# A change to a kernel

A Trainium2 kernel in Tile for eight cores. Each change is traced through the code before it is run; then its result is given, and at the end why.

## The inputs

From the reference program:

~~~python
D_MODEL = 2048
BATCH = 1
SEQ = 256
DEPTH = 1
POOL_WIDTH = D_MODEL // 2
POOL_WINDOWS = (2, 4, 8, 16)
POOL_GROUP = POOL_WIDTH // len(POOL_WINDOWS)
LRU_WIDTH = D_MODEL // 2
LRU_HEADS = 8
LRU_HEAD_DIM = LRU_WIDTH // LRU_HEADS
CONV_WIDTH = 4
LRU_C = 8.0
MIX_WIDTH = POOL_WIDTH + LRU_WIDTH
IN_PROJ_WIDTH = POOL_WIDTH + 2 * LRU_WIDTH
PEER_HEADS = 8
PEER_N_KEYS = 128
PEER_N_EXPERTS = PEER_N_KEYS * PEER_N_KEYS
PEER_D_KEY = 256
PEER_HALF = PEER_D_KEY // 2
PEER_TOPK = 16
PEER_CHUNK = 128
EPS = 1e-6
CHUNK = 64
Q_BLOCK = 128
SB_HEADS = 8
SB_HEAD_DIM = 128
D_SB = SB_HEADS * SB_HEAD_DIM
D_CONV = D_MODEL // 2
CONV_WIDTH_2 = 31
D_FF = 4 * D_MODEL
IN_SPLITS = (D_SB, D_SB, D_SB, D_CONV, D_CONV, D_MODEL, D_MODEL)
D_IN = sum(IN_SPLITS)
_drawn_inputs = setup_float32
def setup_float32(seed=0):
    out = dict(first_inputs(seed))
    for name, value in second_inputs(seed + 1).items():
        if name != "x":
            out[name + "_2"] = value
    return out
def setup_float32(seed=0):
    import zlib
    import numpy as np
    out = dict(_drawn_inputs(seed))
    spreads = {}
    factors = {'pool_b': 3.428,
     'gate_a_b': 22.026,
     'gate_x_b': 21.4,
     'g_pre_mix_2': 3.081,
     'g_conv_ln_2': 46.533,
     'b_conv_ln_2': 44.447,
     'g_post_mix_2': 10.321,
     'g_pre_mlp_2': 32.573,
     'g_post_mlp_2': 62.31,
     'b_in_2': 4.02,
     'b_dw_2': 5.443}
    for name, (base, spread) in spreads.items():
        noise = np.random.default_rng([zlib.crc32(name.encode()), seed]).standard_normal(out[name].shape)
        drawn = base * np.exp(spread * noise) if base else spread * noise
        out[name] = __import__('jax').numpy.asarray(drawn.astype(out[name].dtype))
    for name, factor in factors.items():
        out[name] = (out[name] * factor).astype(out[name].dtype)
    return out
def setup_inputs():
    return {k: jnp.asarray(v).astype(jnp.bfloat16) for k, v in setup_float32(0).items()}
~~~

## The kernel

This version passes the check below.

~~~python
import numpy as np
import ml_dtypes
from concourse import mybir
import concourse.bass as bass
from concourse.kernels.custom_comms import mesh
AX = ("core_a", "core_b", "hbm")
PAIR = ("core_a", "core_b")
RG = [list(range(8))]
ACT = mybir.ActivationFunctionType
ALU = mybir.AluOpType
BF = mybir.dt.bfloat16
F32 = mybir.dt.float32
HF = mybir.dt.float16
U32 = mybir.dt.uint32
D = 2048
S = 256
EPS = 1e-6
def input_shard_spec():
    return {
        "pool_w": (None, PAIR, None, "hbm"),
        "pool_b": (None, PAIR, "hbm"),
        "pool_scale": (None, AX),
        "conv_w": (None, None, AX),
        "conv_b": (None, AX),
        "gate_a_w": (None, AX, None, None),
        "gate_a_b": (None, AX, None),
        "gate_x_w": (None, AX, None, None),
        "gate_x_b": (None, AX, None),
        "lru_lambda": (None, AX),
        "peer_wq": (None, None, AX),
        "peer_keys1": (None, AX, None, None),
        "peer_keys2": (None, AX, None, None),
        "peer_u": (None, AX, None),
        "peer_v": (None, AX, None),
        "w_dw_2": (None, None, AX),
        "b_dw_2": (None, AX),
        "g_conv_ln_2": (None, AX),
        "b_conv_ln_2": (None, AX),
        "w_sb_out_2": (None, None, AX),
        "w_conv_out_2": (None, None, AX),
        "w_o_2": (None, AX, None),
        "w_up_2": (None, None, AX),
        "w_down_2": (None, AX, None),
    }
def _const_pack():
    p = np.arange(128)[:, None]
    f = np.arange(128)[None, :]
    ident = (p == f).astype(np.float32)
    iota = np.broadcast_to(f, (128, 128)).astype(np.float32)
    lt = (p < f).astype(np.float32)
    gt = (p > f).astype(np.float32)
    return np.concatenate([ident, iota, lt, gt], axis=1).astype(ml_dtypes.bfloat16)
def _pool_pack():
    out = np.zeros((8, 256, 256), np.float32)
    s0 = np.arange(256)[:, None]
    s1 = np.arange(256)[None, :]
    for c in range(8):
        w = 2 << (c // 2)
        m = ((s1 - s0) >= 0) & ((s1 - s0) < w)
        out[c] = m / np.minimum(s1 + 1, w) - (s0 == s1)
    return out.astype(np.float16)
def kernel(tc, ins, outs):
    nc = tc.nc
    out = outs[0]
    cpack = nc.inline_tensor(_const_pack(), name="cpack")
    ppack = nc.inline_tensor(_pool_pack(), name="ppack")
    pid = nc.sync.partition_id()
    def bc(ap, dim, n):
        a = ap.unsqueeze(dim)
        shp = list(a.shape)
        shp[dim] = n
        return a.to_broadcast(shp)
    from contextlib import ExitStack
    with ExitStack() as ctx:
        wp = ctx.enter_context(tc.tile_pool(name="wp", bufs=1))
        kp = ctx.enter_context(tc.tile_pool(name="kp", bufs=1))
        xp = ctx.enter_context(tc.tile_pool(name="xp", bufs=2))
        psp = ctx.enter_context(tc.tile_pool(name="psp", bufs=4, space=bass.MemoryType.PSUM))
        pst = ctx.enter_context(tc.tile_pool(name="pst", bufs=3, space=bass.MemoryType.PSUM))
        pss = ctx.enter_context(tc.tile_pool(name="pss", bufs=1, space=bass.MemoryType.PSUM))
        def wu(shape, dt=BF):
            return wp.tile(shape, dt, name="wu", tag="wu", bufs=17)
        def wv2(shape, dt=BF):
            return wp.tile(shape, dt, name="wv", tag="wv", bufs=15)
        def wx(shape, dt=BF):
            return wp.tile(shape, dt, name="wx", tag="wx", bufs=4)
        def b8(shape, dt=BF):
            return kp.tile(shape, dt, name="b8", tag="b8", bufs=6)
        class Arena:
            def __init__(self):
                self.t, self.o = None, 2048
            def __call__(self, shape, dt=F32):
                n = int(np.prod(shape[1:]))
                w = n if dt == F32 else (n + 1) // 2
                if self.o + w > 2048:
                    self.t, self.o = b8([128, 2048], F32), 0
                v = self.t[0:shape[0], self.o:self.o + w]
                self.o += w
                if dt != F32:
                    v = v.bitcast(dt)
                if len(shape) == 3:
                    v = v.rearrange("p (a b) -> p a b", a=shape[1])
                return v
        def kt(shape, dt=BF, name="k"):
            return kp.tile(shape, dt, name=name)
        def mm_ps(shape=(128, 512), dt=F32):
            return psp.tile(list(shape), dt, name="mm", tag="mm")
        def tr_ps(shape, dt=BF):
            return pst.tile(list(shape), dt, name="tr", tag="tr")
        def sm_ps(shape, dt=F32):
            return pss.tile(list(shape), dt, name="sm", tag="sm")
        NOSYNC = mybir.DependencyInfo(mybir.DependencyClass.NoSync, mybir.DependencyReason.DATA)
        SYNC = mybir.DependencyInfo(mybir.DependencyClass.Sync, mybir.DependencyReason.DATA)
        last = {}
        def pin(i):
            e = str(i.ins.engine)
            if e in last:
                tc.add_manual_dep(i.ins, last[e], NOSYNC, reason="order")
            last[e] = i.ins.name
            return i
        def mmul(*a, **k):
            return pin(nc.tensor.matmul(*a, **k))
        def tpose(*a, **k):
            return pin(nc.tensor.transpose(*a, **k))
        def act(*a, **k):
            return pin(nc.scalar.activation(*a, **k))
        def acopy(*a, **k):
            return pin(nc.scalar.copy(*a, **k))
        def table(name):
            pin(nc.scalar.preload_act_table_set(name))
        NLE, EXPT, GELU = "natural_log_exp_and_others", "exp_and_others", "gelu_apprx_tanh_and_others"
        flip = [0]
        def evac(o, i):
            flip[0] ^= 1
            if flip[0]:
                nc.vector.tensor_copy(o, i)
            else:
                acopy(o, i)
        wq_hist = []
        wlim = [1 << 30]
        gate = [None]
        def wdma(o, i):
            ins_ = pin(nc.sync.dma_start(out=o, in_=i))
            n = int(np.prod(o.shape[1:])) * 2
            tot = 0
            for prev, pn in reversed(wq_hist):
                if tot + pn > wlim[0]:
                    tc.add_manual_dep(ins_.ins, prev.ins.name, SYNC, reason="throttle")
                    break
                tot += pn
            if gate[0] is not None:
                tc.add_manual_dep(ins_.ins, gate[0], SYNC, reason="gate")
            wq_hist.append((ins_, n))
            return ins_
        xn = [wx([128, D]) for t in range(2)]
        for t in range(2):
            nc.sync.dma_start(out=xn[t][:], in_=ins["x"][0, t * 128:(t + 1) * 128, :])
        stG = kt([16, 128], name="stG")
        nc.scalar.dma_start(out=stG[:], in_=ins["norm1_g"].rearrange("l (k p) -> (l k) p", p=128))
        table(NLE)
        cst = kt([128, 512], name="cst")
        nc.scalar.dma_start(out=cst[:], in_=cpack[:, :])
        ident = cst[:, 0:128]
        iota = cst[:, 128:256]
        mlt = cst[:, 256:384]
        identh = kt([128, 128], HF, name="identh")
        nc.vector.tensor_copy(identh[:], ident)
        onesb = kt([128, 128], name="onesb")
        nc.vector.memset(onesb[:], 1.0)
        epst = kt([128, 1], F32, name="epst")
        nc.vector.memset(epst[:], EPS)
        stA = kt([22, 128], name="stA")
        row = 0
        def ld(src, n):
            nonlocal row
            nc.gpsimd.dma_start(out=stA[row:row + n, :], in_=src)
            r = row
            row += n
            return r
        r_cw = ld(ins["conv_w"].rearrange("l k p -> (l k) p"), 4)
        r_cb = ld(ins["conv_b"][:, :], 1)
        r_ga = ld(ins["gate_a_b"].rearrange("l g p -> (l g) p"), 1)
        r_gx = ld(ins["gate_x_b"].rearrange("l g p -> (l g) p"), 1)
        r_lm = ld(ins["lru_lambda"][:, :], 1)
        r_pb = ld(ins["pool_b"].rearrange("l g p -> (l g) p"), 1)
        r_psc = ld(ins["pool_scale"][:, :], 1)
        r_bdw = ld(ins["b_dw_2"][:, :], 1)
        r_gln = ld(ins["g_conv_ln_2"][:, :], 1)
        r_bln = ld(ins["b_conv_ln_2"][:, :], 1)
        r_bin = row
        gpid = nc.gpsimd.partition_id()
        ld(ins["b_in_2"][:, 0:5120].rearrange("l (j n) -> (l j) n", n=1024)[:, bass.ds(gpid * 128, 128)], 5)
        for j in range(2):
            ld(ins["b_in_2"][:, bass.ds(gpid * 256 + 5120 + 2048 * j, 256)].rearrange("l (k p) -> (l k) p", p=128), 2)
        gaw = kt([128, 2, 128], name="gaw")
        nc.gpsimd.dma_start(out=gaw[:, 0, :], in_=ins["gate_a_w"][0, 0, :, :])
        nc.gpsimd.dma_start(out=gaw[:, 1, :], in_=ins["gate_x_w"][0, 0, :, :])
        pA = kt([128, 2, 256], HF, name="pA")
        nc.gpsimd.dma_start(out=pA[:], in_=ppack.rearrange("c (t p) s -> p (c t) s", p=128)[:, bass.ds(gpid * 2, 2), :])
        plw = kt([128, 2, 128], name="plw")
        nc.gpsimd.dma_start(out=plw[:], in_=ins["pool_w"].rearrange("l g (t p) j -> p (l g t) j", p=128))
        xo = wx([32, D])
        nc.gpsimd.dma_start(out=xo[:], in_=ins["x"].rearrange("b s d -> (b s) d")[bass.ds(gpid * 32, 32), :])
        stB = kt([127, 128], name="stB")
        for j, nm in enumerate(["norm2_g", "norm_f_g", "g_pre_mix_2", "g_post_mix_2", "g_pre_mlp_2", "g_post_mlp_2"]):
            src = ins[nm]
            src = src.rearrange("(k p) -> k p", p=128) if len(src.shape) == 1 else src.rearrange("l (k p) -> (l k) p", p=128)
            nc.gpsimd.dma_start(out=stB[16 * j:16 * j + 16, :], in_=src)
        nc.gpsimd.dma_start(out=stB[96:127, :], in_=ins["w_dw_2"].rearrange("l k p -> (l k) p"))
        kk = kt([128, 2, 128], name="kk")
        nc.gpsimd.dma_start(out=kk[:, 0, :], in_=ins["peer_keys1"][0, 0, :, :])
        nc.gpsimd.dma_start(out=kk[:, 1, :], in_=ins["peer_keys2"][0, 0, :, :])
        win = [wu([128, 4, 512]) for _ in range(4)]
        wv = ins["w_in"].rearrange("l (k p) n -> p (l k) n", p=128)
        poff = nc.sync.snap((pid // 2) * 256)
        for g in range(4):
            ks = slice(4 * g, 4 * g + 4)
            wdma(win[g][:, :, 256:384], wv[:, ks, bass.ds(pid * 128 + 1024, 128)])
        for g in range(4):
            ks = slice(4 * g, 4 * g + 4)
            wdma(win[g][:, :, 384:512], wv[:, ks, bass.ds(pid * 128 + 2048, 128)])
        for g in range(4):
            ks = slice(4 * g, 4 * g + 4)
            wdma(win[g][:, :, 0:256], wv[:, ks, bass.ds(poff, 256)])
        class Quarters:
            def __init__(self, view, nk):
                self.view, self.nk, self.t = view, nk, {}
            def load(self, c):
                for i in range(self.nk // 2):
                    w = wv2([128, 2, 512])
                    wdma(w[:], self.view[:, 2 * i:2 * i + 2, 512 * c:512 * c + 512])
                    self.t[c, i] = w
            def tile(self, k, d):
                return self.t[d // 4, k // 2][:, k % 2, (d % 4) * 128:(d % 4 + 1) * 128]
        wov = ins["w_out"].rearrange("l (h k p) n -> p (l h) k n", h=2, p=128)
        wout = []
        for c in range(4):
            w = wv2([128, 2, 512])
            wdma(w[:], wov[:, :, bass.ds(pid, 1), 512 * c:512 * c + 512].rearrange("p h k n -> p (h k) n"))
            wout.append(w)
        wlim[0] = 6144
        uraw = []
        for i in range(16):
            if i == 6:
                wqv = ins["peer_wq"].rearrange("l (k p) n -> p (l k) n", p=128)
                wqs = []
                for g in range(2):
                    w = wx([128, 8, 256])
                    wdma(w[:], wqv[:, 8 * g:8 * g + 8, :])
                    wqs.append(w)
            pr = []
            for h in range(2):
                w = wv2([128, 1024])
                wdma(w[:], ins["peer_u"][0, i * 128:(i + 1) * 128, h * 1024:(h + 1) * 1024])
                pr.append(w)
            uraw.append(pr)
        def dcol(pair, d):
            return pair[d // 8][:, (d % 8) * 128:(d % 8 + 1) * 128]
        ones_f = kt([128, 128], F32, name="ones_f")
        nc.vector.memset(ones_f[:], 1.0)
        iota8 = kt([128, 128, 8], name="iota8")
        nc.gpsimd.tensor_copy(iota8[:], bc(iota, 2, 8))
        ltri_f = kt([128, 128], F32, name="ltri_f")
        nc.vector.tensor_copy(ltri_f[:], cst[:, 384:512])
        def small_t(st_, n, name):
            pv = kt([128, n], F32, name=name)
            ps = tr_ps([128, n])
            tpose(ps[:], st_[:], ident[0:n, 0:n])
            nc.vector.tensor_copy(pv[:], ps[:])
            return pv
        pvG = small_t(stG, 16, "pvG")
        zT = b8([128, 16, S], HF)
        zns = []
        for t in range(2):
            junk = b8([128, D])
            ssq = xp.tile([128, 1], F32, name="ssq")
            act(junk[:], xn[t][:], ACT.Square, accum_out=ssq[:])
            ms = xp.tile([128, 1], F32, name="ms0")
            act(ms[:], ssq[:], ACT.Ln, bias=epst[:], scale=1.0 / D)
            rs = xp.tile([128, 1], F32, name="rs0")
            act(rs[:], ms[:], ACT.Exp, scale=-0.5)
            zn = b8([128, D], HF)
            nc.vector.tensor_scalar(zn[:], xn[t][:], rs[:], None, ALU.mult)
            zns.append(zn)
        for t in range(2):
            for g in range(2):
                ps = tr_ps([128, 8, 128], HF)
                for k in range(8):
                    c = 8 * g + k
                    tpose(ps[:, k, :], zns[t][:, c * 128:(c + 1) * 128], identh[:])
                if g == 0:
                    nc.vector.tensor_tensor(
                        zT[:, 8 * g:8 * g + 8, t * 128:(t + 1) * 128], ps[:],
                        bc(pvG[:, 8 * g:8 * g + 8], 2, 128), ALU.mult)
                else:
                    for k in range(8):
                        act(zT[:, 8 + k, t * 128:(t + 1) * 128], ps[:, k, :], ACT.Copy, scale=pvG[:, 8 + k:9 + k])
        ar = Arena()
        xlp = ar([128, S + 4])
        nc.vector.memset(xlp[:, 0:3], 0.0)
        ps_x = mm_ps([128, S])
        for k in range(16):
            mmul(ps_x[:], win[k // 4][:, k % 4, 256:384], zT[:, k, :], start=(k == 0), stop=(k == 15))
        acopy(xlp[:, 3:S + 3], ps_x[:])
        pvA = small_t(stA, 22, "pvA")
        def pa(r):
            return pvA[:, r:r + 1]
        lam = pa(r_lm)
        sc = kt([128, 8], F32, name="sc")
        act(sc[:, 0:1], lam, ACT.Abs)
        act(sc[:, 1:2], sc[:, 0:1], ACT.Exp, scale=-1.0)
        act(sc[:, 2:3], sc[:, 1:2], ACT.Ln, bias=1.0)
        table(EXPT)
        nc.vector.tensor_scalar(sc[:, 3:4], lam, 0.0, None, ALU.min)
        nc.vector.tensor_tensor(sc[:, 4:5], sc[:, 3:4], sc[:, 2:3], ALU.subtract)
        nc.vector.tensor_scalar(sc[:, 5:6], sc[:, 4:5], 8.0, None, ALU.mult)
        c8 = sc[:, 5:6]
        nc8 = kt([128, 1], F32, name="nc8")
        nc.vector.tensor_scalar(nc8[:], c8, -1.0, None, ALU.mult)
        hb = kt([128, 2], F32, name="hb")
        nc.vector.tensor_scalar(hb[:], pvA[:, r_ga:r_ga + 2], 0.5, None, ALU.mult)
        xc = ar([128, S])
        nc.vector.tensor_scalar(xc[:], xlp[:, 0:S], pa(r_cw), pa(r_cb), ALU.mult, ALU.add)
        for j in range(1, 4):
            nc.vector.scalar_tensor_tensor(xc[:], xlp[:, j:j + S], pa(r_cw + j), xc[:], ALU.mult, ALU.add)
        xcb = ar([128, S], HF)
        nc.vector.tensor_copy(xcb[:], xc[:])
        ps_g = mm_ps([128, S])
        for k in range(16):
            mmul(ps_g[:], win[k // 4][:, k % 4, 384:512], zT[:, k, :], start=(k == 0), stop=(k == 15))
        gl = ar([128, S])
        acopy(gl[:], ps_g[:])
        g2 = ar([128, S])
        act(g2[:], ps_g[:], ACT.Square)
        nc.vector.tensor_scalar(g2[:], g2[:], 0.044715, 1.0, ALU.mult, ALU.add)
        nc.vector.tensor_tensor(g2[:], g2[:], gl[:], ALU.mult)
        uN = ar([128, 2, 256], HF)
        def pool_proj(t):
            ps = mm_ps([128, 256])
            for k in range(16):
                mmul(ps[:], zT[:, k, t * 128:(t + 1) * 128], win[k // 4][:, k % 4, 0:256], start=(k == 0), stop=(k == 15))
            return ps
        ps0 = pool_proj(0)
        gt_ = []
        for h in range(2):
            ps = mm_ps([128, S])
            mmul(ps[:], gaw[:, h, :], xcb[:], start=True, stop=True)
            th = ar([128, S])
            act(th[:], ps[:], ACT.Tanh, bias=hb[:, h:h + 1], scale=0.5)
            nc.vector.tensor_scalar(th[:], th[:], 0.5, 0.5, ALU.mult, ALU.add)
            gt_.append(th)
        nc.vector.tensor_copy(uN[:, 0, :], ps0[:])
        act(g2[:], g2[:], ACT.Tanh, scale=0.7978845608028654)
        nc.vector.scalar_tensor_tensor(g2[:], g2[:], 1.0, gl[:], ALU.add, ALU.mult)
        av = ar([128, S])
        act(av[:], gt_[0][:], ACT.Exp, scale=c8)
        tv = ar([128, S])
        act(tv[:], gt_[0][:], ACT.Tanh, scale=nc8[:])
        table(NLE)
        a2 = ar([128, S])
        nc.vector.tensor_tensor(a2[:], av[:], av[:], ALU.mult)
        nc.vector.scalar_tensor_tensor(a2[:], a2[:], 1.0, tv[:], ALU.add, ALU.mult)
        nc.vector.tensor_scalar(a2[:], a2[:], 1e-18, None, ALU.max)
        ps1 = pool_proj(1)
        nc.vector.tensor_copy(uN[:, 1, :], ps1[:])
        act(a2[:], a2[:], ACT.Ln)
        act(a2[:], a2[:], ACT.Exp, scale=0.5)
        bv = ar([128, S])
        nc.vector.tensor_tensor(bv[:], gt_[1][:], xc[:], ALU.mult)
        nc.vector.tensor_tensor(bv[:], bv[:], a2[:], ALU.mult)
        hv = ar([128, S])
        nc.vector.tensor_tensor_scan(hv[:], av[:], bv[:], 0.0, ALU.mult, ALU.add)
        yT = ar([128, 2, S], HF)
        nc.vector.scalar_tensor_tensor(yT[:, 1, :], hv[:], 0.5, g2[:], ALU.mult, ALU.mult)
        dT = ar([128, 2, S], HF)
        for c in range(2):
            ps = mm_ps([128, S])
            for t in range(2):
                mmul(ps[:], uN[:, t, c * 128:(c + 1) * 128], pA[:, t, :], start=(t == 0), stop=(t == 1))
            acopy(dT[:, c, :], ps[:])
        ps = mm_ps([128, S])
        for c in range(2):
            mmul(ps[:], plw[:, c, :], dT[:, c, :], start=(c == 0), stop=(c == 1))
        nc.vector.tensor_scalar(yT[:, 0, :], ps[:], pa(r_pb), pa(r_psc), ALU.add, ALU.mult)
        pvB = small_t(stB, 127, "pvB")
        xT = kt([128, 16, 32], name="xT")
        ps = tr_ps([128, 16, 32])
        for k in range(16):
            tpose(ps[:, k, :], xo[:, k * 128:(k + 1) * 128], ident[0:32, 0:32])
        acopy(xT[:], ps[:])
        kT = kt([128, 2, 128], F32, name="kT")
        ps = tr_ps([128, 2, 128])
        for h in range(2):
            tpose(ps[:, h, :], kk[:, h, :], ident)
        acopy(kT[:], ps[:])
        uT = []
        def load_uT(n):
            for _ in range(n):
                i = len(uT)
                w = wu([128, 16, 128])
                for g in range(2):
                    ps = tr_ps([128, 8, 128])
                    for k in range(8):
                        tpose(ps[:, k, :], dcol(uraw[i], 8 * g + k), ident)
                    (acopy if uT_act[0] else evac)(w[:, 8 * g:8 * g + 8, :], ps[:])
                uT.append(w)
        uT_act = [False]
        load_uT(3)
        CH = ((0, 6), (6, 12), (12, 16))
        def partial_rs(lhs, rhs, nk, dt_, idm, post, between=None):
            pt = b8([128, 4096], dt_)
            rv = b8([128, 4096], dt_)
            def part(t, c):
                return t[:, 256 * CH[c][0]:256 * CH[c][1]].rearrange("p (s f) -> p s f", s=8)
            with tc.collective(replica_groups=RG, shared_outs=[rv[:]], sems=len(CH)) as cc:
                for c, (d0, d1) in enumerate(CH):
                    for d in range(d0, d1, 2):
                        ps = mm_ps([128, 2, 256])
                        for j in range(2):
                            for k in range(nk):
                                mmul(ps[:, j, :], lhs(k, d + j), rhs(k), start=(k == 0), stop=(k == nk - 1))
                        for j in range(2):
                            o = (d - d0 + j) * 32
                            evac(part(pt, c)[:, :, o:o + 32], ps[:, j, :].rearrange("p (s t) -> p s t", s=8))
                    inc = cc.remote_dma_broadcast_einops(part(rv, c), part(pt, c), remote_sem=cc.sems[c], rearrange="R p S f -> S p R f")
                    cc.wait_inc(cc.sems[c], inc, acquire=[part(rv, c)])
                gate[0] = cc.last_trigger.ins.name
            for c, (d0, d1) in enumerate(CH):
                if between is not None:
                    between(c)
                n = 32 * (d1 - d0)
                acc = mm_ps([128, n])
                for r in range(8):
                    mmul(acc[:], idm, part(rv, c)[:, r, :], start=(r == 0), stop=(r == 7))
                post(c, acc[:].rearrange("p (k t) -> p k t", t=32))
        def n512(name, dt=F32, bufs=1):
            return xp.tile([128, 16, 32], dt, name=name, tag=name, bufs=bufs)
        def n32(name):
            return xp.tile([128, 32], F32, name=name, tag=name)
        class Stats:
            def __init__(self, n):
                self.ps = [(sm_ps if j == 0 else mm_ps)([128, 32])[:] for j in range(n)]
            def sq(self, j, c, src):
                n = src.shape[1]
                q = xp.tile([128, 8, 32], BF, name="sq", tag="sq", bufs=4)
                act(q[:, 0:n, :], src, ACT.Square)
                for k in range(n):
                    mmul(self.ps[j], onesb[:], q[:, k, :], start=(c == 0 and k == 0), stop=(c == -1 and k == n - 1))
        def rsqrt(src, name):
            l = n32("lnr")
            act(l[:], src, ACT.Ln, bias=epst[:], scale=1.0 / D)
            r = n32(name)
            act(r[:], l[:], ACT.Exp, scale=-0.5)
            return r
        def hc(t, c):
            return t[:, 8 * c:8 * c + 8, :]
        def cc_(t, c):
            return t[:, CH[c][0]:CH[c][1], :]
        def st_c(c):
            return -1 if c == len(CH) - 1 else c
        def mul_bc(o, a, r):
            nc.vector.tensor_tensor(o, a, bc(r[:], 1, 8), ALU.mult)
        def gvec(j, c):
            return bc(pvB[:, 16 * j + CH[c][0]:16 * j + CH[c][1]], 2, 32)
        def gather(fill):
            al = b8([128, 2, 8, 8, 32], HF)
            zp = kp.tile([128, 2, 8, 32], HF, name="zpre", tag="zpre")
            with tc.collective(replica_groups=RG, shared_outs=[al[:]], sems=2) as cc:
                for c in range(2):
                    fill(c, zp[:, c])
                    inc = cc.remote_dma_broadcast_einops(
                        al[:, c].rearrange("p r k t -> p r (k t)"), zp[:, c].rearrange("p k t -> p (k t)"),
                        remote_sem=cc.sems[c], repeat="R p f -> S p R f")
                    cc.wait_inc(cc.sems[c], inc, acquire=[al[:, c]])
                gate[0] = cc.last_trigger.ins.name
            return lambda k: al[:, k // 8, :, k % 8, :]
        def v3(ap):
            return ap.rearrange("p (r t) -> p r t", r=8)
        def mm16(outs_, lhs, z):
            for hh in range(2):
                for o, l in zip(outs_, lhs):
                    for k in range(8 * hh, 8 * hh + 8):
                        mmul(v3(o), l(k), z(k), start=(k == 0), stop=(k == 15))
        h1 = kt([128, 16, 32], F32, name="h1")
        hg = n512("hg")
        st = Stats(1)
        def post1(c, acc):
            nc.vector.tensor_tensor(cc_(h1, c), cc_(xT, c), acc, ALU.add)
            st.sq(0, st_c(c), cc_(h1, c))
            nc.vector.tensor_tensor(cc_(hg, c), cc_(h1, c), gvec(0, c), ALU.mult)
        partial_rs(lambda k, d: wout[d // 4][:, k, (d % 4) * 128:(d % 4 + 1) * 128], lambda k: yT[:, k, :], 2, HF, identh[:], post1,
                   lambda c: load_uT(1 if c else 2))
        rs = rsqrt(st.ps[0], "ra")
        table(GELU)
        z2a = gather(lambda c, o: mul_bc(o, hc(hg, c), rs))
        load_uT(3)
        uT_act[0] = True
        wlim[0] = 8192
        vwl = Quarters(ins["peer_v"][0].rearrange("(k p) n -> p k n", p=128), 16)
        vwl.load(0)
        vwl.load(1)
        aSt = b8([128, 16, S])
        nU = [0]
        def expert_act(n):
            for _ in range(n):
                i = nU[0]
                ps = mm_ps([128, S])
                mm16([ps[:]], [lambda k: uT[i][:, k, :]], z2a)
                act(aSt[:, i, :], ps[:], ACT.Gelu_apprx_tanh)
                nU[0] += 1
                if len(uT) < 16:
                    load_uT(1)
        qT = kt([128, 2, S], F32, name="qT")
        ps_q = [mm_ps([128, S]) for _ in range(2)]
        mm16([p[:] for p in ps_q], [lambda k, h=h: wqs[k // 8][:, k % 8, h * 128:(h + 1) * 128] for h in range(2)], z2a)
        acopy(qT[:, 0, :], ps_q[0][:])
        nc.vector.tensor_copy(qT[:, 1, :], ps_q[1][:])
        ss = []
        for t in range(2):
            ps = mm_ps([128, 2, 128])
            for h in range(2):
                mmul(ps[:, h, :], qT[:, h, t * 128:(t + 1) * 128], kT[:, h, :], start=True, stop=True)
            s = xp.tile([128, 2, 128], F32, name="s")
            acopy(s[:], ps[:])
            ss.append(s)
        Ls = sm_ps([16, 3, S], BF)
        iota16 = iota[:, 0:16]
        for t in range(2):
            s = ss[t]
            V = xp.tile([128, 2, 16], F32, name="V")
            I = xp.tile([128, 2, 16], U32, name="I")
            s2 = xp.tile([128, 2, 128], F32, name="s2", bufs=1)
            for h in range(2):
                nc.vector.max(V[:, h, 0:8], s[:, h, :])
                nc.vector.max_index(I[:, h, 0:8], V[:, h, 0:8], s[:, h, :])
                nc.vector.match_replace(s2[:, h, :], V[:, h, 0:8], s[:, h, :], -3.0e38)
                nc.vector.max(V[:, h, 8:16], s2[:, h, :])
                nc.vector.max_index(I[:, h, 8:16], V[:, h, 8:16], s2[:, h, :])
            If = xp.tile([128, 2, 16], BF, name="If")
            nc.vector.tensor_copy(If[:], I[:])
            cand = xp.tile([128, 16, 16], F32, name="cand")
            nc.vector.tensor_tensor(cand[:], bc(V[:, 0, :], 2, 16), bc(V[:, 1, :], 1, 16), ALU.add)
            cf = cand[:].rearrange("p a b -> p (a b)")
            T = xp.tile([128, 16], F32, name="T")
            P = xp.tile([128, 16], U32, name="P")
            c2 = xp.tile([128, 256], F32, name="c2", bufs=1)
            nc.vector.max(T[:, 0:8], cf)
            nc.vector.max_index(P[:, 0:8], T[:, 0:8], cf)
            nc.vector.match_replace(c2[:], T[:, 0:8], cf, -3.0e38)
            nc.vector.max(T[:, 8:16], c2[:])
            nc.vector.max_index(P[:, 8:16], T[:, 8:16], c2[:])
            expert_act(1 if t else 2)
            dd = xp.tile([128, 16], F32, name="dd")
            nc.vector.tensor_scalar(dd[:], T[:], T[:, 0:1], None, ALU.subtract)
            ee = xp.tile([128, 16], F32, name="ee")
            act(dd[:], dd[:], ACT.Tanh, scale=0.5)
            ab = xp.tile([128, 2, 16], U32, name="ab")
            nc.vector.tensor_scalar(ab[:, 0, :], P[:], 4, None, ALU.logical_shift_right)
            nc.vector.tensor_scalar(ab[:, 1, :], P[:], 15, None, ALU.bitwise_and)
            abf = xp.tile([128, 2, 16], BF, name="abf")
            nc.vector.tensor_copy(abf[:], ab[:])
            L = xp.tile([128, 3, 16], BF, name="L")
            for h in range(2):
                eq = xp.tile([128, 16, 16], BF, name="eq")
                nc.vector.tensor_tensor(eq[:], bc(abf[:, h, :], 2, 16), bc(iota16, 1, 16), ALU.is_equal)
                nc.vector.tensor_tensor(eq[:], eq[:], bc(If[:, h, :], 1, 16), ALU.mult)
                with nc.allow_low_precision("small integers"):
                    nc.vector.tensor_reduce(L[:, h, :], eq[:], mybir.AxisListType.X, ALU.add)
            nc.vector.tensor_scalar(ee[:], dd[:], -1.0, 1.0, ALU.mult, ALU.add)
            nc.vector.reciprocal(ee[:], ee[:])
            nc.vector.scalar_tensor_tensor(ee[:], dd[:], 1.0, ee[:], ALU.add, ALU.mult)
            se = xp.tile([128, 1], F32, name="se")
            nc.vector.tensor_reduce(se[:], ee[:], mybir.AxisListType.X, ALU.add)
            nc.vector.reciprocal(se[:], se[:])
            nc.vector.tensor_scalar(L[:, 2, :], ee[:], se[:], None, ALU.mult)
            expert_act(1)
            for c in range(3):
                tpose(Ls[:, c, t * 128:(t + 1) * 128], L[:, c, :], ident)
        Lp = kt([16, 8, 3, 32], name="Lp")
        for c in range(3):
            nc.vector.tensor_copy(Lp[:, :, c, :], Ls[:, c, :].rearrange("p (s t) -> p s t", s=8))
        Lr = kt([128, 3, 32], name="Lr")
        Gs = b8([128, 8, 16, 32])
        Gr = b8([128, 8, 16, 32])
        with tc.collective(replica_groups=RG, shared_outs=[Lr[:], Gr[:]], sems=2) as cc:
            inc = cc.remote_dma_broadcast_einops(
                Lr[:].rearrange("p c t -> p (c t)"), Lp[:].rearrange("p s c t -> p s (c t)"),
                remote_sem=cc.sems[0], rearrange="R k S f -> S (R k) f")
            cc.wait_inc(cc.sems[0], inc, acquire=[Lr[:]])
            expert_act(1)
            for b in range(4):
                tb = slice(8 * b, 8 * b + 8)
                oo = wx([128, 2, 128, 8])
                o1, o2 = oo[:, 0], oo[:, 1]
                nc.vector.tensor_tensor(o1, iota8[:], bc(Lr[:, 0, tb], 1, 128), ALU.is_equal)
                nc.vector.tensor_tensor(o1, o1, bc(Lr[:, 2, tb], 1, 128), ALU.mult)
                nc.vector.tensor_tensor(o2, iota8[:], bc(Lr[:, 1, tb], 1, 128), ALU.is_equal)
                expert_act(1)
                for g in range(2):
                    ps = tr_ps([128, 4, 128], F32)
                    for j in range(4):
                        mmul(ps[:, j, :], o2[:, :, 4 * g + j], o1[:, :, 4 * g + j], start=True, stop=True)
                    t0 = 8 * b + 4 * g
                    evac(Gs[:].rearrange("p s i t -> p (s i) t")[:, :, t0:t0 + 4], ps[:].rearrange("p t i -> p i t"))
            inc = cc.remote_dma_broadcast_einops(
                Gr[:].rearrange("p r i t -> p r (i t)"), Gs[:].rearrange("p s i t -> p s (i t)"),
                remote_sem=cc.sems[1], rearrange="R p S f -> S p R f")
            cc.wait_inc(cc.sems[1], inc, acquire=[Gr[:]])
        expert_act(16 - nU[0])
        w2 = []
        w2v = ins["w_in_2"].rearrange("l (k p) n -> p (l k) n", p=128)
        for base in (3072, 4096, 0, 1024, 2048):
            w = wu([128, 16, 128])
            for g in range(4):
                wdma(w[:, 4 * g:4 * g + 4, :], w2v[:, 4 * g:4 * g + 4, bass.ds(pid * 128 + base, 128)])
            w2.append(w)
        w2g = []
        for base in (5120, 7168):
            for g in range(2):
                w = wu([128, 8, 256])
                wdma(w[:], w2v[:, 8 * g:8 * g + 8, bass.ds(pid * 256 + base, 256)])
                w2g.append(w)
        wso = []
        for nm in ("w_sb_out_2", "w_conv_out_2"):
            w = wu([128, 8, 256])
            wdma(w[:], ins[nm].rearrange("l (k p) n -> p (l k) n", p=128))
            wso.append(w)
        vwl.load(2)
        wo = []
        for h in range(2):
            w = wu([128, D])
            wdma(w[:], ins["w_o_2"][0, h * 128:(h + 1) * 128, :])
            wo.append(w)
        vwl.load(3)
        wup = []
        wuv = ins["w_up_2"].rearrange("l (k p) n -> p (l k) n", p=128)
        def load_wup(n):
            for g in range(len(wup), len(wup) + n):
                w = wu([128, 2, 1024])
                wdma(w[:], wuv[:, 2 * g:2 * g + 2, :])
                wup.append(w)
        load_wup(4)
        for i in range(16):
            nc.vector.tensor_tensor(v3(aSt[:, i, :]), v3(aSt[:, i, :]), Gr[:, :, i, :], ALU.mult)
        table(NLE)
        dgs = [wx([128, 16, 128]) for _ in range(2)]
        for j in range(31):
            nc.vector.tensor_scalar(dgs[j // 16][:, j % 16, :], ident, pvB[:, 96 + j:97 + j], None, ALU.mult)
        hf = n512("hf")
        hg2 = n512("hg")
        st2 = Stats(2)
        def post2(c, acc):
            nc.vector.tensor_tensor(cc_(h1, c), cc_(h1, c), acc, ALU.add)
            st2.sq(0, st_c(c), cc_(h1, c))
            nc.vector.tensor_tensor(cc_(hf, c), cc_(h1, c), gvec(1, c), ALU.mult)
            st2.sq(1, st_c(c), cc_(hf, c))
            nc.vector.tensor_tensor(cc_(hg2, c), cc_(hf, c), gvec(2, c), ALU.mult)
        partial_rs(vwl.tile, lambda k: aSt[:, k, :], 16, BF, ident, post2)
        l2 = n32("lnr")
        act(l2[:], st2.ps[0], ACT.Ln, bias=epst[:], scale=1.0 / D)
        rr = n32("rr")
        act(rr[:], l2[:], ACT.Exp, scale=-1.0)
        ra2 = n32("ra")
        act(ra2[:], l2[:], ACT.Exp, scale=-0.5)
        nc.vector.tensor_tensor(rr[:], rr[:], st2.ps[1], ALU.mult)
        rb = rsqrt(rr[:], "rb")
        nc.vector.tensor_tensor(rb[:], rb[:], ra2[:], ALU.mult)
        z3 = gather(lambda c, o: mul_bc(o, hc(hg2, c), rb))
        table(EXPT)
        x2 = kt([128, 16, 32], F32, name="x2")
        for c in range(2):
            mul_bc(hc(x2, c), hc(hf, c), ra2)
        load_wup(4)
        def w2l(j):
            return lambda k: w2[j][:, k, :]
        b_in = [pa(r_bin + 3), pa(r_bin + 4), pa(r_bin + 0), pa(r_bin + 1), pa(r_bin + 2)]
        hb2 = kt([128, 5], F32, name="hb2")
        nc.vector.tensor_scalar(hb2[:, 0:1], pa(r_bin + 4), 0.5, None, ALU.mult)
        nc.vector.tensor_scalar(hb2[:, 1:5], pvA[:, r_bin + 5:r_bin + 9], 0.5, None, ALU.mult)
        ar = Arena()
        up_ = ar([128, 32 + S], BF)
        nc.vector.memset(up_[:, 0:30], 0.0)
        ps_a, ps_b = mm_ps([128, S]), mm_ps([128, S])
        mm16([ps_a[:], ps_b[:]], [w2l(0), w2l(1)], z3)
        sg = xp.tile([128, S], F32, name="sg", bufs=1)
        act(sg[:], ps_b[:], ACT.Tanh, bias=hb2[:, 0:1], scale=0.5)
        table(NLE)
        nc.vector.tensor_scalar(sg[:], sg[:], 0.5, 0.5, ALU.mult, ALU.add)
        nc.vector.scalar_tensor_tensor(up_[:, 30:30 + S], ps_a[:], b_in[0], sg[:], ALU.add, ALU.mult)
        qkv = ar([128, 3, S], BF)
        def proj_qkv(j):
            ps = mm_ps([128, S])
            mm16([ps[:]], [w2l(2 + j)], z3)
            nc.vector.tensor_scalar(qkv[:, j, :], ps[:], b_in[2 + j], None, ALU.add)
        sgt = ar([128, 4, S])
        def proj_gate(j):
            ps = tr_ps([128, S], F32)
            mm16([ps[:]], [lambda k: w2g[2 * (j // 2) + k // 8][:, k % 8, (j % 2) * 128:(j % 2 + 1) * 128]], z3)
            return ps
        proj_qkv(0)
        psc = mm_ps([128, S])
        for j in range(31):
            mmul(psc[:], dgs[j // 16][:, j % 16, :], up_[:, j:j + S], start=(j == 0), stop=(j == 30))
        uc = ar([128, 2, S])
        nc.vector.tensor_scalar(uc[:, 0, :], psc[:], pa(r_bdw), None, ALU.add)
        act(uc[:, 1, :], psc[:], ACT.Square, bias=pa(r_bdw))
        proj_qkv(1)
        pst_ = mm_ps([128, 512])
        mmul(pst_[:], ones_f[:], uc[:].rearrange("p a s -> p (a s)"), start=True, stop=True)
        st1 = kt([1, 512], F32, name="st1")
        nc.vector.tensor_copy(st1[:], pst_[0:1, :])
        sta = kt([8, 512], F32, name="sta")
        oua = b8([128, 2, 8, S])
        with tc.collective(replica_groups=RG, shared_outs=[sta[:], oua[:]], sems=3) as cc:
            inc = cc.remote_dma_broadcast_einops(sta[:], st1[:], remote_sem=cc.sems[0], repeat="R p f -> S (R p) f")
            cc.wait_inc(cc.sems[0], inc, acquire=[sta[:]])
            scale = 1.0 / float(np.sqrt(128.0))
            psz = mm_ps([128, 384])
            mmul(psz[:, 0:256], qkv[:, 1, 0:128], qkv[:, 0, :], start=True, stop=True)
            mmul(psz[:, 256:384], qkv[:, 1, 128:256], qkv[:, 0, 128:256], start=True, stop=True)
            za = ar([128, 384])
            lz = ar([128, 384])
            l1 = ar([128, 384])
            ls = ar([128, 384])
            act(za[:], psz[:], ACT.Abs, scale=scale)
            act(lz[:], za[:], ACT.Exp, scale=-1.0)
            act(lz[:], lz[:], ACT.Ln, bias=1.0)
            nc.vector.tensor_scalar(l1[:], psz[:], -scale, 0.0, ALU.mult, ALU.min)
            nc.vector.tensor_tensor(l1[:], l1[:], lz[:], ALU.subtract)
            for o in (0, 256):
                nc.vector.tensor_tensor(l1[:, o:o + 128], l1[:, o:o + 128], mlt, ALU.mult)
            nc.vector.tensor_scalar(ls[:], psz[:], scale, 0.0, ALU.mult, ALU.min)
            nc.vector.tensor_tensor(ls[:], ls[:], lz[:], ALU.subtract)
            proj_qkv(2)
            pg0 = proj_gate(0)
            vN = ar([128, 2, 128], BF)
            ps = tr_ps([128, 2, 128])
            for t in range(2):
                tpose(ps[:, t, :], qkv[:, 2, t * 128:(t + 1) * 128], ident)
            nc.vector.tensor_copy(vN[:], ps[:])
            psf = mm_ps([128, 384])
            mmul(psf[:, 0:128], ltri_f[:], l1[:, 0:128], start=True, stop=True)
            mmul(psf[:, 128:256], ltri_f[:], l1[:, 128:256], start=True, stop=False)
            mmul(psf[:, 128:256], ones_f[:], l1[:, 256:384], start=False, stop=True)
            mmul(psf[:, 256:384], ltri_f[:], l1[:, 256:384], start=True, stop=True)
            nc.vector.tensor_tensor(ls[:], ls[:], psf[:], ALU.add)
            aT = ar([128, 384], BF)
            act(aT[:], ls[:], ACT.Exp)
            for o in (0, 256):
                nc.vector.tensor_tensor(aT[:, o:o + 128], aT[:, o:o + 128], mlt, ALU.mult)
            pg1 = proj_gate(1)
            psl = mm_ps([128, 512])
            mmul(psl[:], ones_f[0:8, :], sta[:], start=True, stop=True)
            mu = ar([128, S])
            nc.vector.tensor_scalar(mu[:], psl[:, 0:S], 1.0 / 1024, None, ALU.mult)
            var = ar([128, S])
            nc.vector.tensor_tensor(var[:], mu[:], mu[:], ALU.mult)
            nc.vector.scalar_tensor_tensor(var[:], psl[:, S:], 1.0 / 1024, var[:], ALU.mult, ALU.subtract)
            nc.vector.tensor_scalar(var[:], var[:], 0.0, EPS, ALU.max, ALU.add)
            act(var[:], var[:], ACT.Ln)
            act(var[:], var[:], ACT.Exp, scale=-0.5)
            table(EXPT)
            pso = mm_ps([128, S])
            mmul(pso[:, 0:128], vN[:, 0, :], aT[:, 0:128], start=True, stop=True)
            mmul(pso[:, 128:256], vN[:, 0, :], aT[:, 128:256], start=True, stop=False)
            mmul(pso[:, 128:256], vN[:, 1, :], aT[:, 256:384], start=False, stop=True)
            oT = kt([128, S], name="oT")
            nc.vector.tensor_copy(oT[:], pso[:])
            inc = cc.remote_dma_broadcast_einops(oua[:, 0], oT[:], remote_sem=cc.sems[1], repeat="R p f -> S p R f")
            cc.wait_inc(cc.sems[1], inc, acquire=[oua[:, 0]])
            nc.vector.tensor_tensor(mu[:], uc[:, 0, :], mu[:], ALU.subtract)
            nc.vector.tensor_tensor(mu[:], mu[:], var[:], ALU.mult)
            nc.vector.tensor_scalar(mu[:], mu[:], pa(r_gln), pa(r_bln), ALU.mult, ALU.add)
            act(var[:], mu[:], ACT.Tanh, scale=0.5)
            nc.vector.tensor_scalar(var[:], var[:], 0.5, 0.5, ALU.mult, ALU.add)
            uU = kt([128, S], name="uU")
            nc.vector.tensor_tensor(uU[:], mu[:], var[:], ALU.mult)
            inc = cc.remote_dma_broadcast_einops(oua[:, 1], uU[:], remote_sem=cc.sems[2], repeat="R p f -> S p R f")
            cc.wait_inc(cc.sems[2], inc, acquire=[oua[:, 1]])
        for j in range(4):
            pg = [pg0, pg1][j] if j < 2 else proj_gate(j)
            act(sgt[:, j, :], pg[:], ACT.Tanh, bias=hb2[:, 1 + j:2 + j], scale=0.5)
            nc.vector.tensor_scalar(sgt[:, j, :], sgt[:, j, :], 0.5, 0.5, ALU.mult, ALU.add)
        table(NLE)
        mT = ar([128, 2, S], BF)
        for a in range(2):
            for c in range(2):
                ps = mm_ps([128, S])
                for k in range(8):
                    mmul(ps[:], wso[a][:, k, c * 128:(c + 1) * 128], oua[:, a, k, :], start=(k == 0), stop=(k == 7))
                m = sgt[:, 2 * a + c, :]
                nc.vector.tensor_tensor(m, m, ps[:], ALU.mult)
        for c in range(2):
            nc.vector.tensor_tensor(mT[:, c, :], sgt[:, c, :], sgt[:, 2 + c, :], ALU.add)
        hf3 = n512("hf")
        hg3 = n512("hg")
        st3 = Stats(2)
        def post3(c, acc):
            st3.sq(0, st_c(c), acc)
            nc.vector.tensor_tensor(cc_(hf3, c), acc, gvec(3, c), ALU.mult)
        partial_rs(lambda k, d: wo[k][:, d * 128:(d + 1) * 128], lambda k: mT[:, k, :], 2, BF, ident, post3)
        ra3 = rsqrt(st3.ps[0], "ra")
        for c in range(2):
            mul_bc(hc(hf3, c), hc(hf3, c), ra3)
            nc.vector.tensor_tensor(hc(x2, c), hc(hf3, c), hc(x2, c), ALU.add)
            st3.sq(1, -c, hc(x2, c))
            nc.vector.tensor_tensor(hc(hg3, c), hc(x2, c), bc(pvB[:, 64 + 8 * c:72 + 8 * c], 2, 32), ALU.mult)
        rb3 = rsqrt(st3.ps[1], "rb")
        z4 = gather(lambda c, o: mul_bc(o, hc(hg3, c), rb3))
        wdl = Quarters(ins["w_down_2"][0].rearrange("(k p) n -> p k n", p=128), 8)
        for c in range(4):
            wdl.load(c)
        fT = b8([128, 8, S])
        for f2 in range(0, 8, 2):
            pf = [mm_ps([128, S]) for _ in range(2)]
            mm16([p[:] for p in pf], [lambda k, f=f: wup[k // 2][:, k % 2, f * 128:(f + 1) * 128] for f in (f2, f2 + 1)], z4)
            for j in range(2):
                rl = xp.tile([128, S], F32, name="rl")
                act(rl[:], pf[j][:], ACT.Relu)
                nc.vector.tensor_tensor(fT[:, f2 + j, :], rl[:], pf[j][:], ALU.mult)
        hf4 = n512("hf")
        st4 = Stats(1)
        def post4(c, acc):
            st4.sq(0, st_c(c), acc)
            nc.vector.tensor_tensor(cc_(hf4, c), acc, gvec(5, c), ALU.mult)
        partial_rs(wdl.tile, lambda k: fT[:, k, :], 8, BF, ident, post4)
        ra4 = rsqrt(st4.ps[0], "ra")
        fa = b8([128, 2, 8, 256])
        fin = kt([128, 2, 256], name="fin")
        ov = out.rearrange("b (r t) (c k f) -> c k t (b r) f", t=32, c=2, k=4)
        with tc.collective(replica_groups=RG, shared_outs=[fa[:]], sems=2) as cc:
            for c in range(2):
                mul_bc(hc(hf4, c), hc(hf4, c), ra4)
                xog = xp.tile([128, 2, 4, 32], BF, name="xog")
                nc.vector.tensor_tensor(xog[:].rearrange("p g k t -> p k g t"), hc(hf4, c).rearrange("p (k g) t -> p k g t", g=2),
                                        hc(x2, c).rearrange("p (k g) t -> p k g t", g=2), ALU.add)
                ps = tr_ps([128, 2, 128])
                for g in range(2):
                    tpose(ps[:, g, :], xog[:, g, :, :].rearrange("p k t -> p (k t)"), ident)
                nc.vector.tensor_copy(fin[:, c, :], ps[:].rearrange("p g d -> p (g d)"))
                inc = cc.remote_dma_broadcast_einops(fa[:, c], fin[:, c, :], remote_sem=cc.sems[c], repeat="R p f -> S p R f")
                cc.wait_inc(cc.sems[c], inc, acquire=[fa[:, c]])
        for c in range(2):
            for k in range(4):
                (nc.sync if k % 2 == 0 else nc.scalar).dma_start(out=ov[c, k], in_=fa[32 * k:32 * k + 32, c, :, :])
~~~

## The check

Each version is built for the chip and then run in the instruction-level simulator with its race detector on. The run must end, and the outputs must be finite and agree with the reference within bounds. A version can fail by a data race, a semaphore race, a deadlock, NaN or inf, wrong values, a read of memory that it has not written, or a refusal by the build. The simulator fills memory that was never written with NaN and refuses most reads of bytes that still belong to an earlier tile. Tile gives a tile its slot at its first write; tiles of one tag take their slots in the order in which the code first writes them, while other ready work may be reordered; a deadlock over slots is found when the kernel is built.

## Change 1, to the kernel above

~~~diff
--- before.py
+++ after.py
@@ -81,7 +81,7 @@
         def wu(shape, dt=BF):
             return wp.tile(shape, dt, name="wu", tag="wu", bufs=17)
         def wv2(shape, dt=BF):
-            return wp.tile(shape, dt, name="wv", tag="wv", bufs=15)
+            return wp.tile(shape, dt, name="wv", tag="wv", bufs=16)
         def wx(shape, dt=BF):
             return wp.tile(shape, dt, name="wx", tag="wx", bufs=4)
         def b8(shape, dt=BF):
~~~

### Trace

1. The diff has one hunk: in `wv2`, `bufs=15` becomes `bufs=16` for tag "wv" of pool `wp`. It touches one more slot of that tag in SBUF. No shape, index, semaphore, PSUM tag, DMA or instruction is altered. Users of the tag are `wout` (4 tiles), `uraw` (16 × 2 tiles), and `Quarters.load` for `vwl` and `wdl`.

2. Slot size. `wv2([128, 2, 512])` is 1024 bf16 elements, 2048 B per partition, and `wv2([128, 1024])` is also 2048 B. The tag grows from 15 × 2048 = 30720 B to 16 × 2048 = 32768 B.

3. Does the extra slot disturb reuse? With 15 slots, the four `wout` tiles and `uraw` pairs 0 to 4 (10 tiles) make 14; pair 5 takes slot 15 and then waits for a release. With 16, pair 5 fits whole and pair 6 waits. First writes stay in code order and every reuse still follows the old tile's readers. More slots make each allocation wait on fewer releases, so no new cycle follows. The `throttle` edges depend on `wq_hist` bytes, not on slots, and are unchanged. This closes for races and deadlock.

4. Does the slot fit? The Trainium skill, on SBUF, gives 224 KiB active less 16 KiB of descriptor scratch, about 208 KiB usable, or 212992 B per partition. Large tags first:
 - wu: 17 × 4096 = 69632.
 - wv: 32768 after the change.
 - wx: 4 × 4096 = 16384.
 - b8: 6 × 8192 = 49152 (for instance `[128, 2048]` F32).
 - Together 167936.

5. The single tiles of `kp`, rounded to 32 B:
 - stG 256, cst 1024, identh 256, onesb 256, epst 32, stA 256: 2080.
 - gaw 512, pA 1024, plw 512, stB 256, kk 512: 2816, running 4896.
 - ones_f 512, iota8 2048, ltri_f 512: 3072, running 7968.
 - pvG 64, pvA 96, pvB 512, sc 32, nc8 32, hb 32: 768, running 8736.
 - xT 1024, kT 1024, h1 2048, qT 2048: 6144, running 14880.
 - Lp 1536, Lr 192, x2 2048, hb2 32: 3808, running 18688.
 - st1 2048, sta 2048 (few partitions, but reserved on all), oT 512, uU 512, fin 1024, zpre 1024: 7168, running 25856.

6. The tiles of `xp`, default two slots:
 - ssq, ms0, rs0: 3 × 64 = 192.
 - hf and hg, one slot each: 4096. sq: 4 × 512 = 2048. lnr, ra, rr, rb: 4 × 256 = 1024. Running 7360.
 - s 2048, V 256, I 256, s2 (one slot) 1024: running 10944.
 - If 128, cand 2048, T 128, P 128, c2 (one slot) 1024: running 14400.
 - dd 128, ee 128, ab 256, abf 128, L 192, eq 1024, se 64: running 16320.
 - sg (one slot) 1024, rl 2048, xog 1024: running 20416.

7. Total after the change: 167936 + 25856 + 20416 = 214208 B, against 212992 B. It is over by 1216 B. Before the change the total was 212160 B, which leaves 832 B free and agrees with the earlier version passing.

8. Could the rounding be what tips it? Without rounding, `kp` loses 28 + 8 + 4 + 28 + 24 + 12 = 104 B and the four one-column `xp` tags (ssq, ms0, rs0, se) lose 4 × 56 = 224 B. The total is then 213880 B, still 888 B over. The rounding does not decide it.

9. Could memory be shared in time between pools? All three SBUF pools are entered through `ctx.enter_context(...)` on one `ExitStack` and stay open to the end of `kernel`, so their areas coexist. Tags repeat only where names do (for instance "hf", "hg", "lnr", "ra", "rb", "zpre"), and those were counted once. PSUM pools `psp`, `pst`, `pss` use 4 + 3 + 1 = 8 banks, untouched by the diff.

10. Weighing. The dataflow stays sound: an added slot only relaxes waits. The space does not: 832 B free cannot hold 2048 B more. The overrun holds on every schedule and is met at the build, before anything runs. The remaining doubt is the word "about" in the 208 KiB limit, since the overrun is little more than 1 KiB. The forecast is a refusal for lack of SBUF space.

Verdict before the run: the build refuses it (chance of passing: 6 in 100).

### Result

The version was refused by the build.

~~~text
ValueError: Not enough space for pool "xp" with 19.9375 kb per partition, max_allocated=0 in MemoryType.SB. There was 18.59375 kb per partition left
Pool allocated at kernel.py:88
~~~

## Trying a fix

Step 7 found this overrun. The message confirms its 20416 B for "xp" (19.9375 kb), but 18.59375 kb is left: 1376 B short. The sixteenth "wv" slot stays; qT and x2, 2048 B each with disjoint lives, can share one.

~~~diff
--- before.py
+++ after.py
@@ -511,5 +511,5 @@
                 if len(uT) < 16:
                     load_uT(1)
-        qT = kt([128, 2, S], F32, name="qT")
+        qT = kp.tile([128, 2, S], F32, name="qT", tag="qx", bufs=1)
         ps_q = [mm_ps([128, S]) for _ in range(2)]
         mm16([p[:] for p in ps_q], [lambda k, h=h: wqs[k // 8][:, k % 8, h * 128:(h + 1) * 128] for h in range(2)], z2a)
@@ -668,5 +668,5 @@
         z3 = gather(lambda c, o: mul_bc(o, hc(hg2, c), rb))
         table(EXPT)
-        x2 = kt([128, 16, 32], F32, name="x2")
+        x2 = kp.tile([128, 16, 32], F32, name="x2", tag="qx", bufs=1)
         for c in range(2):
             mul_bc(hc(x2, c), hc(hf, c), ra2)
~~~

One 2048 B slot disappears from "kp", which covers the 1376 B shortage and leaves 672 B. The new risk is the added wait: the first write of `x2` now waits for the score matmuls that read `qT`. Those matmuls feed the expert weights, which come before `z3` and `x2`, and neither tile is remote, so no cycle or race should follow. A fault hidden by the build refusal remains a small possibility. Chance of passing: 92 in 100.

The patched version passed the check.

The pass confirms that one shared slot for `qT` and `x2` makes room for the sixteenth "wv" slot, so the patch cures the fault. It does not show the margin of 672 B, which is arithmetic, and the patched version was not run on a chip. The patch gives up separate storage: the first write of `x2` now waits for the last read of `qT`. `st1`, one row that reserves 2048 B, is another place.

## Why change 1 failed

The deciding rule is that SBUF pools open together must fit together: `wp`, `kp` and `xp` stand on one `ExitStack`, and `xp`, opened last, gets what the other two leave. The refusal itself shows this; the Trainium skill's page on SBUF gives only the approximate limit. Before the change, a margin smaller than one "wv" slot protected these lines.

On a chip. The build refuses this version, so no program exists and nothing reaches a chip.

The trace in hindsight. The forecast was right. Step 7 decided it, on the sums of steps 4 to 6, and step 6's total for `xp` holds exactly, padding included.

Step 7, "over by 1216 B", is false: the true figure is 1376 B. Its "leaves 832 B free" is false too: 672 B. Step 8, "still 888 B over", becomes 1048 B by the same correction. Step 10, "832 B free cannot hold 2048 B more", repeats the wrong margin.

The traced `wp` and `kp` sum, 193792 B, plus the 19040 B left gives 212832 B, 160 B under the 212992 B assumed; the printed code does not show where those bytes go. The result settles step 10's doubt about the approximate limit.

To carry over. When a change raises `bufs` on a tag, multiply the added slots by the tag's largest tile and compare with the room left after all pools open at once, counting a one-row tile as bytes on every partition.
